# A change to a kernel

A Trainium2 kernel in raw Bass. Each change is traced through the code before it is run; then its result is given, and at the end why.

## The inputs

From the reference program:

~~~python
D_MODEL = 1024
BATCH = 1
SEQ = 256
DEPTH = 2
GRID_W = 64
CTX_LEN = 256
N_MIXERS = 4
EPS = 1e-6
ROPE_THETA = 10000.0
Q_BLOCK = 128
FNET_GROUPS = 8
FNET_GROUP_DIM = D_MODEL // FNET_GROUPS
DIFF_HEAD_DIM = 64
DIFF_HEADS = D_MODEL // (2 * DIFF_HEAD_DIM)
HGRN_EXPAND = 128
HGRN_HEADS = D_MODEL // HGRN_EXPAND
HGRN_HEAD_V = D_MODEL // HGRN_HEADS
HGRN_FORGET_DIM = HGRN_HEADS * HGRN_EXPAND
HGRN_CHUNK = 64
GQA_HEAD_DIM = 128
GQA_Q_HEADS = D_MODEL // GQA_HEAD_DIM
GQA_KV_HEADS = 2
GQA_GROUP = GQA_Q_HEADS // GQA_KV_HEADS
D_FF = -(-8 * D_MODEL // (3 * 256)) * 256
N_FNET_LAYERS = len(range(0, DEPTH, N_MIXERS))
N_DIFF_LAYERS = len(range(1, DEPTH, N_MIXERS))
N_HGRN_LAYERS = len(range(2, DEPTH, N_MIXERS))
N_GQA_LAYERS = len(range(3, DEPTH, N_MIXERS))
DEPTH_2 = 1
D_MIX = D_MODEL
D_LRU = D_MIX // 2
LRU_HEADS = 8
LRU_HEAD_DIM = D_LRU // LRU_HEADS
CONV_WIDTH = 4
LRU_C = 8.0
D_GLA = D_MIX - D_LRU
GLA_HEADS = 4
GLA_DV = D_GLA // GLA_HEADS
TOP_K = 2
def setup_inputs(seed=0):
    out = dict(first_inputs(seed))
    for name, value in second_inputs(seed + 1).items():
        if name != "x":
            out[name + "_2"] = value
    return out
def setup_inputs(seed=0):
    import zlib
    import numpy as np
    out = dict(_drawn_inputs(seed))
    spreads = {}
    factors = {'diff_q_gain': 3.458,
     'diff_k_gain': 4.78,
     'lru_br_2': 18.485,
     'lru_bi_2': 3.961,
     'gla_ba_2': 8.0,
     'b_coarse_2': 8.0,
     'b_fine_2': 8.0,
     'diff_subln_gain': 2.671}
    for name, (base, spread) in spreads.items():
        noise = np.random.default_rng([zlib.crc32(name.encode()), seed]).standard_normal(out[name].shape)
        drawn = base * np.exp(spread * noise) if base else spread * noise
        out[name] = __import__('jax').numpy.asarray(drawn.astype(out[name].dtype))
    for name, factor in factors.items():
        out[name] = (out[name] * factor).astype(out[name].dtype)
    return out
~~~

## The kernel

This version passes the check below. Parts that the changes do not touch are left out, as marked.

~~~python
import math
from contextlib import ExitStack
import numpy as np
import concourse.bass as bass
from concourse import mybir
F32 = mybir.dt.float32
F32R = mybir.dt.float32r
I32 = mybir.dt.int32
U32 = mybir.dt.uint32
ALU = mybir.AluOpType
ACT = mybir.ActivationFunctionType
AX = mybir.AxisListType.X
P = 128
D = 1024
KC = 8
L = 256
L2 = 512
# ... lines 18 to 20 left out
NP = NE // 2
EPS = 1e-6
LAM_INIT = 0.8 - 0.6 * math.exp(-0.3 * 1)
BW = 2048
# ... lines 25 to 31 left out
NCOL = 0
# ... lines 33 to 36 left out
KAT = {}
NCON = 0
# ... lines 39 to 46 stand in the diff
for _n, _k in ROPE:
    RAT[_n] = (NRO, NRO + _k)
    NRO += _k
# ... lines 50 to 53 left out
NSM = 0
# ... lines 55 to 61 left out
for _l in range(2):
    SPLIT += [("fin", _l, b) for b in range(22)] + [("fout", _l, half, kb) for half in range(2) for kb in range(6)]
    if _l == 0:
        SPLIT += [("din", b) for b in DIN] + [("dout", b) for b in range(4)]
SPLIT += [("win", b) for b in WIN] + [("wout", b) for b in range(4)]
# ... lines 67 to 78 stand in the diff
NPRE = len(STREAM)
MOE = []
# ... lines 81 to 87 left out
NBLK = len(STREAM)
# ... lines 89 to 93 left out
class Signal:
    def __init__(self, sem, events):
        self.sem, self.value, self.count, self.total = sem, {}, 0, len(events)
# ... lines 97 to 99 left out
    def at(self, *name):
        return self.sem, self.value[name]
    def up(self, *name):
        self.count += 1
        assert self.value[name] == self.count, name
        return self.sem, 1
    def end(self):
        return self.sem, self.total
class Chain:
    def __init__(self, sem):
        self.sem, self.count = sem, 0
    def up(self):
        self.count += 1
# ... lines 113 to 119 stand in the diff
            return ctx.enter_context(nc.sbuf_tensor(name, shape, dt))
        def sem(name):
            return ctx.enter_context(nc.semaphore(name))
        def signal(name, events):
            return Signal(sem(name), events)
        ring = sb("ring", [P, RING, BW])
        cols = sb("cols", [P, NCOL])
        cons = sb("cons", [P, NCON])
        small = sb("small", [P, NSM])
        wa2 = sb("wa2", [16, 256])
        xT = sb("xT", [P, KC, L2])
        rst = sb("rst", [P, 2, L2])
        tmp = sb("tmp", [P, 4, L2])
        mod = sb("mod", [P, 3, 96])
# ... lines 134 to 137 left out
        tiny = sb("tiny", [P, 256])
# ... lines 139 to 141 left out
        def own(name, shape, dt=F32):
            g = nc.sbuf_tensor(name, shape, dt)
            stage.append(g)
            return g.__enter__()
        def give_back(keep=0):
            while len(stage) > keep:
# ... lines 148 to 158 stand in the diff
        NSP = (2, 4)
        stage_sum = []
        def ffn_memory(layer):
            n = FN[layer]
            FH.append((own(f"Hh{layer}", [P, KC, n], F32R), own(f"Hl{layer}", [P, KC, n], F32R)))
# ... lines 164 to 170 left out
        AH = (own("Hh", [P, KC, L2], F32R), own("Hl", [P, KC, L2], F32R))
        A4 = own("heads4", [P, 4, 2, L], F32R)
        give_back(4)
        att = own("att", [P, 15872])
        give_back(2)
        ffn_memory(1)
        XH = (own("Hh2", [P, KC, L], F32R), own("Hl2", [P, KC, L], F32R))
        XM = (own("Mh", [P, KC, L], F32R), own("Ml", [P, KC, L], F32R))
        wls = own("wls", [P, 2, KC * 16], F32R)
        mx = own("mx", [P, 14608])
        give_back()
        hM = sb("hTm", [P, KC, L])
        Sw = sb("Sw", [P, NP, L])
# ... lines 184 to 189 left out
        bank = [twin[i // 2][:, (i % 2) * 512:(i % 2 + 1) * 512] for i in range(8)]
        def part(mem, off, *shape):
            n = int(np.prod(shape))
            v = mem[:, off:off + n]
            if len(shape) == 2:
                return v.rearrange("p (a b) -> p a b", a=shape[0])
            if len(shape) == 3:
                return v.rearrange("p (a b c) -> p a b c", a=shape[0], b=shape[1])
            return v
        def chunks(v):
            v = v.rearrange("p a b c -> p (a b c)") if len(v.shape) == 4 else v.rearrange("p a b -> p (a b)")
            return v[:, 0:KC * L2].rearrange("p (k n) -> p k n", k=KC)
        def flat(v):
            return v.rearrange("p a b -> p (a b)")
        def col(name, i=0, n=1):
            a = CAT[name][0] + i
            return cols[:, a:a + n]
# ... lines 207 to 210 left out
        def rop(name):
            return rope[:, RAT[name][0]:RAT[name][1]]
        def modcol(layer, s, chunk6, c):
            o = s * 48 + chunk6 * 8 + c
            return mod[:, layer, o:o + 1]
        eps = lcol[:, 60:61]
# ... lines 217 to 223 stand in the diff
        NORM_A = {}
        for r in range(6):
            for s in range(len(NORM_STREAMS[r])):
# ... lines 227 to 238 stand in the diff
            slot = n % RING if i < 0 else (NPRE + i % RING2) % RING if i % RING2 < RING else i % RING2
            uses[slot] = uses.get(slot, 0) + 1
# ... lines 241 to 271 left out
        s_wmm = signal("weight_products", events)
        s_cond = signal("conditions_ready", [("c0",), ("c2",)])
        s_zero = signal("cleared", [("cact",), ("eps",), ("pick",), ("lx",), ("sT",)])
        events = []
        for n, (layer, s) in enumerate(SETS):
# ... lines 277 to 281 left out
        s_arow = signal("ada_rows", [(n,) for n in range(9)])
        s_adat = signal("ada_columns", [(n,) for n in range(9)])
# ... lines 284 to 304 stand in the diff
        s_hid = signal("ffn_hidden", [(ly, k) for ly in range(2) for k in range(FC)])
        halves = [(ly, half, k) for ly in range(2) for half in range(2) for k in range(FC)]
# ... lines 307 to 380 left out
        d_wbc = signal("d_weights_wide", [(x,) for x in range(NE)])
        d_sil = signal("d_gates", [(x, f) for x in range(NE) for f in range(4)])
# ... lines 383 to 391 stand in the diff
        rotA, rotB = part(att, 8192, 2, 512), part(att, 9216, 2, 512)
        diag = part(att, 8192, 8, P)
        usq = part(att, 10240, 512)
        uy, usin, uz = (part(att, 10752 + 1024 * i, 2, 512) for i in range(3))
        WT = part(att, 10240, 6, 512)
# ... lines 397 to 401 left out
        rope = part(att, 14848, NRO)
# ... lines 403 to 461 left out
        def sync(e):
            def used(tag):
                if tag[0] == "ada":
                    signal = s_adv if tag[1] == 1 else s_adam
                    e.wait_ge(*signal.at(3 * tag[1] + tag[2], tag[3]))
# ... lines 467 to 472 stand in the diff
                    used(STREAM[n - RING])
                elif i == RING:
                    e.wait_ge(*s_mxx.end())
                elif i >= RING2:
# ... lines 477 to 484 stand in the diff
            e.dma_start(out_d, hM[:, :, 0:L]).then_inc(s_out, 16)
            e.wait_ge(s_out, 16)
        def pe(e):
            def ada_rows(n, ks):
                layer, s = SETS[n]
                for k in ks:
                    tag = ("ada", layer, s, k)
                    w = block_of(tag)
                    e.wait_ge(*landed(tag))
                    if k == 0 and n:
                        e.wait_ge(*s_arow.at(n - 1))
                    for g in range(4):
                        t = e.matmul(bank[7][32 * g:32 * g + 32, :], cact[:, 1 if layer == 2 else 0, k, :], w[:, g * 512:(g + 1) * 512],
                                     start=k == 0, stop=k == 7)
                    t.then_inc(*s_adam.up(n, k))
# ... lines 500 to 506 left out
            def ada_cols(n):
                e.wait_ge(*s_arow.at(n))
                if n:
                    e.wait_ge(*s_mod.at(n - 1, 0 if n > 6 else 1))
# ... lines 511 to 526 stand in the diff
                e.wait_ge(*s_log.at(m, 1))
                return [w[:, m % 2, 0:width(tag)].rearrange("p (k c) -> p k c", k=k) for w in (whi, wlo)]
            def mm3(out, w, x, start, stop, swap=False):
                for n, (i, j) in enumerate(((0, 0), (0, 1), (1, 0))):
# ... lines 531 to 603 stand in the diff
                        ws = parts(("fin", layer, 2 * bp + what), KC)
# ... lines 605 to 619 left out
                for half in range(2):
                    for kb in range(6):
                        kn = 4 if kb < 5 else 2
                        ws = parts(("fout", layer, half, kb), kn)
# ... lines 624 to 1068 left out
            def up(p):
                for i in range(2):
                    x = 2 * p + i
                    e.wait_ge(*d_selv.at(x))
                    e.wait_ge(*d_cta.at("comb"))
                    if p:
                        e.wait_ge(*d_hid.at(2 * p - 2, 3))
                    e.matmul(bank[4 + i][:, 0:L], selb[0:NE, :], combT[0:NE, :], start=True, stop=True).then_inc(*d_selp.up(x))
                all_tokens(p, "eg")
                all_tokens(p, "eu")
# ... lines 1079 to 1099 left out
        def act(e):
            at = [0]
            def split(upto):
                while at[0] < min(upto, 4 * len(SPLIT)):
                    m, h = divmod(at[0], 4)
                    at[0] += 1
                    w, hi, _ = quarter(m, h)
                    if h == 0:
                        e.wait_ge(*landed(SPLIT[m]))
                        if m >= 2:
                            e.wait_ge(*s_wmm.at("done", m - 2))
                    e.activation(hi, w, ACT.Copy).then_inc(*s_hi.up(m, h))
            def arow_of(i):
                e.wait_ge(*s_adam.at("rows", i))
# ... lines 1114 to 1135 stand in the diff
                            e.wait_ge(*modulated(layer, s, chunk6))
# ... lines 1137 to 1175 stand in the diff
                for bp in range(11):
                    for what in range(2):
                        split(4 * (BLK["fin", layer, 2 * bp + what] + 2))
                        for m in range(2):
                            if what == 0:
                                e.wait_ge(*s_wmm.at("fin", layer, 2 * bp, m))
# ... lines 1182 to 1186 left out
                for half in range(2):
                    pairs_done = 0
                    for kb in range(6):
                        kn = 4 if kb < 5 else 2
                        m = BLK["fout", layer, half, kb]
                        for kk in range(kn):
                            while pairs_done < min(FC, 4 * kb + kk + nsp):
# ... lines 1194 to 1196 left out
                                if k >= nsp:
                                    e.wait_ge(*s_wmm.at("fout", layer, half, k - nsp))
                                elif half:
                                    e.wait_ge(*s_wmm.at("fend", layer, 0, 3))
# ... lines 1201 to 1207 stand in the diff
            squares(2, lambda c: e.wait_ge(*s_fx.at(0, c, 1)))
            root(2)
            high(2)
            arow_of(6)
            def keep_unit(u):
                what, b, pr = UNITS[u]
                dst = (qT if what == "q" else kT)[:, 2 * b:2 * b + 2, pr * L:(pr + 1) * L]
                e.wait_ge(*s_ut.at(u))
                e.activation(dst, bank[6 + u % 2][:, :].rearrange("p (h n) -> p h n", h=2), ACT.Copy).then_inc(*s_uk.up(u))
            for u in range(12):
# ... lines 1218 to 1222 left out
                e.activation(usum[:, 8 * (u % 2):8 * (u % 2) + 8], usum[:, 8 * (u % 2):8 * (u % 2) + 8], ACT.Sqrt, bias=eps,
                             scale=1.0 / 64).then_inc(*s_uroot.up(u))
                if u >= 2:
                    keep_unit(u - 2)
            def exps(j):
# ... lines 1228 to 1230 left out
                for c in range(2):
                    t = e.activation(pbufs[j % 3][:, c, :], score_bank(j)[:, c * L2:(c + 1) * L2], ACT.Exp, bias=mneg[:, 2 * j + c:2 * j + c + 1],
                                     accum_out=esum[:, 2 * j + c:2 * j + c + 1])
# ... lines 1234 to 1415 left out
        def pool(e):
            e.memset(cact[:, :, :, :], 0.0).then_inc(*s_zero.up("cact"))
            e.memset(eps, EPS).then_inc(*s_zero.up("eps"))
# ... lines 1419 to 1422 left out
            e.memset(pick[:, 1, 2:32], 0.0).then_inc(*s_zero.up("pick"))
            at = [0]
            def split(upto):
                while at[0] < min(upto, len(SPLIT)):
                    m = at[0]
                    at[0] += 1
# ... lines 1429 to 1434 stand in the diff
            e.wait_ge(*s_tab.at("scaled"))
# ... lines 1436 to 1490 left out
        own_v = Chain(sem("dve_own"))
# ... lines 1492 to 1508 left out
        def dve(e):
            at = [0]
            def split(upto):
                while at[0] < min(upto, 4 * len(SPLIT)):
                    m, h = divmod(at[0], 4)
                    at[0] += 1
                    if h != 1:
                        w, hi, lo = quarter(m, h)
                        e.wait_ge(*s_hi.at(m, h))
                        e.tensor_tensor(lo, w, hi.bitcast(F32), ALU.subtract).then_inc(*s_lov.up(m, h))
            def mods(n):
                layer, half = SETS[n]
                e.wait_ge(*s_adat.at(n))
                pv = bank[6][:, 0:32].rearrange("p (j g s) -> p s g j", j=4, g=4)
                for s in range(1 if layer == 2 else 2):
                    o = s * 48 + half * 16
                    e.tensor_tensor(mod[:, layer, o:o + 16].rearrange("p (g j) -> p g j", g=4), pv[:, s, :, :],
                                    col(f"ada{layer}", half * 16, 16).rearrange("p (g j) -> p g j", g=4), ALU.add).then_inc(*s_mod.up(n, s))
            def weigh(p, s):
# ... lines 1528 to 1538 left out
                else:
# ... lines 1540 to 1559 stand in the diff
                e.reciprocal(rst[:, 0, 0:n], rst[:, 0, 0:n]).then_inc(*own_v.up())
                e.wait_ge(*own_v.now())
                pair = 1 <= r < 5
                def low(c):
                    layer, chunk6 = NORM_MOD[r]
                    hi, lo = NORM_DST[r]
                    for s, (a, b) in enumerate(NORM_STREAMS[r]):
                        e.wait_ge(*s_nh.at(r, c, s))
                        e.scalar_tensor_tensor(lo[:, c, a:b], NORM_SQ[r][:, c, a:b], modcol(layer, s, chunk6, c), hi[:, c, a:b].bitcast(F32),
                                               ALU.add, ALU.subtract).then_inc(*s_nl.up(r, c, s))
                for c in range(KC):
                    for s, (a, b) in enumerate(NORM_STREAMS[r]):
                        y = (hM if r == 6 else NORM_SQ[r])[:, c, a:b]
                        e.scalar_tensor_tensor(y, xT[:, c, a:b], NORM_A[r, s][:, c:c + 1], rst[:, 0, a:b], ALU.mult, ALU.mult).then_inc(*s_ny.up(r, c, s))
                    if pair and c:
                        low(c - 1)
# ... lines 1576 to 1595 stand in the diff
                e.wait_ge(*s_fna.at(c))
# ... lines 1597 to 1608 stand in the diff
                        split(4 * (BLK["fin", layer, 2 * bp + what] + 2))
                        for m in range(2):
                            if what == 1:
                                e.wait_ge(*s_wmm.at("fin", layer, 2 * bp + 1, m))
# ... lines 1613 to 1617 left out
                for half in range(2):
                    pairs_done = 0
                    for kb in range(6):
# ... lines 1621 to 1631 left out
                        if kb == 5:
                            for q in range(4):
                                c = half * 4 + q
                                e.wait_ge(*s_wmm.at("fend", layer, half, q))
                                for s in range(ns):
                                    r = slice(s * L, (s + 1) * L)
                                    e.scalar_tensor_tensor(xT[:, c, r], bank[c % 6][:, r], modcol(layer, s, 5, c), xT[:, c, r],
                                                           ALU.mult, ALU.add).then_inc(*s_fx.up(layer, c, s))
            def ada_fin(p, m):
                weigh(p, m)
                if m and p in (10, 18):
                    mods(2 + p // 8)
            def ada_fout(j, kk):
                if j < 2 and kk % 2:
                    weigh(22 + j, kk // 2)
# ... lines 1647 to 1653 stand in the diff
            lr = rop("lamrow").rearrange("p (a b) -> p a b", a=4)
            e.wait_ge(s_rope_in, 16)
            e.tensor_tensor(tiny[:, 0:64], lr[:, 0, :], lr[:, 1, :], ALU.mult).then_inc(*own_v.up())
            e.tensor_tensor(tiny[:, 64:128], lr[:, 2, :], lr[:, 3, :], ALU.mult).then_inc(*own_v.up())
            e.wait_ge(*own_v.now())
            e.tensor_reduce(lcol[:, 0:2], tiny[:, 0:128].rearrange("p (a b) -> p a b", a=2), AX, ALU.add).then_inc(*s_lam.up("sum"))
            e.tensor_scalar(sgc, col("sg"), 1.0 - LAM_INIT, None, ALU.mult).then_inc(*s_lam.up("sg"))
# ... lines 1661 to 2042 left out
        def dve_dense(e):
            def select(x):
                e.tensor_copy(selb[0:NE, :], ident[0:NE, x:x + 1].to_broadcast([NE, P])).then_inc(*d_selv.up(x))
            for p in range(NP):
# ... lines 2047 to 2051 left out
                for i in range(2):
# ... lines 2053 to 2056 left out
                    for f in range(4):
                        dst = hide[:, p % 2, i, f, :]
# ... lines 2059 to 2075 left out
        @block.tensor
        def _(e):
# ... lines 2078 to 2097 stand in the diff
    put("tri", np.triu(np.ones((P, P)), 1))
    put("iota", np.tile(np.arange(8) - 99.0, (P, 1)))
    sel = np.zeros((P, 8))
# ... lines 2101 to 2104 left out
def rotation():
# ... lines 2106 to 2109 left out
    a = a.astype(np.float64).reshape(2, P, 32).transpose(1, 0, 2)
    return np.concatenate([np.cos(a), np.cos(a)], 2), np.concatenate([-np.sin(a), np.sin(a)], 2)
def kernel(**inputs):
    import concourse.bacc as bacc
    from concourse.bass_utils import run_bass_kernel_spmd
# ... lines 2115 to 2124 stand in the diff
    def rowblock(m, r, n, h):
        return m[r * 512:r * 512 + n * P, h * 512:(h + 1) * 512].reshape(n, P, 512).transpose(1, 0, 2).reshape(P, -1)
    wblk = np.zeros((NBLK, P, BW), np.float32)
    for n, t in enumerate(STREAM):
        if t[0] == "ada":
# ... lines 2130 to 2146 left out
    cols = np.zeros((P, NCOL), np.float32)
    def put(name, a):
        cols[:, CAT[name][0]:CAT[name][1]] = np.ascontiguousarray(a).reshape(-1, P).T
# ... lines 2150 to 2167 left out
    rope = np.zeros((P, NRO), np.float32)
# ... lines 2169 to 2177 left out
    small = np.zeros((P, NSM), np.float32)
# ... lines 2179 to 2184 left out
    for name, src in (("wr", "lru_wr_2"), ("wi", "lru_wi_2")):
        a = np.zeros((P, 4, P), np.float32)
        for h in range(8):
            r = slice(64 * (h % 2), 64 * (h % 2) + 64)
# ... lines 2189 to 2197 stand in the diff
~~~

## The check

Each version is built for the chip and then run in the instruction-level simulator with its race detector on. The run must end, and the outputs must be finite and agree with the reference within bounds. A version can fail by a data race, a semaphore race, a deadlock, NaN or inf, wrong values, a read of memory that it has not written, or a refusal by the build. The simulator fills memory that was never written with NaN and refuses most reads of bytes that still belong to an earlier tile.

## Change 1, to the kernel above

~~~diff
--- before.py
+++ after.py
@@ -39,8 +39,7 @@
 for _n, _k in CONS:
     KAT[_n] = (NCON, NCON + _k)
     NCON += _k
-FOUR = [("cdsd", 256), ("cl", 512), ("nsl", 512)]
-FAT = {"cdsd": (0, 256), "cl": (256, 768), "nsl": (768, 1280)}
+NDFT = 768
 ROPE = [("lamrow", 256), ("qgain", 256), ("kgain", 256), ("cosr", 128), ("sinr", 128)]
 RAT = {}
 NRO = 0
@@ -67,12 +66,14 @@
 BLK = {t: m for m, t in enumerate(SPLIT)}
 def width(tag):
     return BW // 2 if tag[0] == "fout" and tag[3] == 5 else BW
-STREAM = [("ada", 0, s, k) for s in range(3) for k in range(8)]
+STREAM = [("ada", 0, 0, k) for k in range(8)]
 _first = BLK["fin", 0, 0]
 for _m, _t in enumerate(SPLIT):
     STREAM.append(_t)
     if 1 <= _m - _first <= 24:
         STREAM.append(("ada", 1) + divmod(_m - _first - 1, 8))
+    if _t in (("fnet", 1), ("fnet", 3)):
+        STREAM += [("ada", 0, (_t[1] + 1) // 2, k) for k in range(8)]
     for _s, _after in enumerate((("din", DIN[0]), ("fin", 1, 0), ("win", WIN[0]))):
         if _t == _after:
             STREAM += [("ada", 2, _s, k) for k in range(8)]
@@ -113,7 +114,7 @@
         return self.sem, 1
     def now(self):
         return self.sem, self.count
-def program(nc, wblk, cols_d, cons_d, small_d, wa2_d, xin_d, dft_d, rope_d, out_d):
+def program(nc, wblk, cols_d, cons_d, small_d, wa2_d, xin_d, xnat_d, dft_d, rope_d, out_d):
     ctx = ExitStack()
     with ctx:
         def sb(name, shape, dt=F32):
@@ -148,11 +149,14 @@
                 stage.pop().__exit__(None, None, None)
         whi = own("whi", [P, 2, BW], F32R)
         wlo = own("wlo", [P, 2, BW], F32R)
-        hT = own("hT", [P, KC, L2])
-        U = own("U", [P, 4, KC, 256])
-        dft = own("dft", [P, 1280])
         yh = own("yh", [P, KC, L2], F32R)
         yl = own("yl", [P, KC, L2], F32R)
+        xnat = own("xnat", [P, 4, D])
+        Z = own("Z", [P, KC, 2, 256])
+        fs = own("fs", [P, 4, 256])
+        fsum = own("fsum", [P, 2, 2, 256])
+        qsum = own("qsum", [P, 2, 2, 127])
+        dft = own("dft", [P, NDFT])
         give_back(2)
         FN = (L2, L)
         FH, FHID, FHSP, FSIL = [], [], [], []
@@ -217,7 +221,7 @@
         ident, ones = con("ident"), con("ones")
         LAT, CX = (0, L), (L, L2)
         NORM_N = (L2, L2, L2, L, L, L, L)
-        NORM_SQ = (chunks(U), chunks(FHID[0]), part(att, 0, KC, L2), chunks(FHID[1]), part(mx, 0, KC, L2), chunks(Sw), chunks(Sw))
+        NORM_SQ = (None, chunks(FHID[0]), part(att, 0, KC, L2), chunks(FHID[1]), part(mx, 0, KC, L2), chunks(Sw), chunks(Sw))
         NORM_STREAMS = ((LAT, CX), (LAT, CX), (LAT, CX), (LAT,), (LAT,), (LAT,), (LAT,))
         NORM_MOD = ((0, 0), (0, 3), (1, 0), (1, 3), (2, 0), (2, 3), None)
         NORM_GAIN = (("ng", 0), ("ng", 8), ("ng", 16), ("ng", 24), ("gmix", 0), ("gffn", 0), ("gfin", 0))
@@ -227,12 +231,13 @@
                 o = 8 * len(NORM_A)
                 NORM_A[r, s] = amod[:, o:o + 8]
         NORM_A[6, 0] = col("gfin", 0, 8)
-        NORM_DST = (hT, FH[0], AH, FH[1], XH, hM, hM)
-        SUM_BANK = (5, 5, 3, 5, 3, 5, 4)
+        NORM_DST = (None, FH[0], AH, FH[1], XH, hM, hM)
+        SUM_BANK = (None, 5, 3, 5, 3, 5, 4)
         s_ring = [sem(f"ring{i}_landed") for i in range(RING2)]
         s_cols, s_cons, s_x = sem("cols_landed"), sem("cons_landed"), sem("x_landed")
         s_dft, s_small, s_wa2, s_out = sem("dft_landed"), sem("small_landed"), sem("wa2_landed"), sem("out_stored")
         s_rope_in = sem("rope_landed")
+        s_tile = [sem(f"tile{t}_landed") for t in range(4)]
         slots, landings, uses = {}, {}, {}
         for n in range(NBLK):
             i = n - NPRE
@@ -284,21 +289,28 @@
         s_mod = signal("modulation", [(n, s) for n in range(9) for s in range(1 if n >= 6 else 2)])
         def modulated(layer, s, chunk6):
             return s_mod.at(3 * layer + chunk6 // 2, s)
-        s_sqa = signal("squares_act", [(r, c) for r in range(7) for c in range(0, KC, 2)])
-        s_sqv = signal("squares_dve", [(r, c) for r in range(7) for c in range(1, KC, 2)])
-        s_sum = signal("sums", [(r,) for r in range(7)])
-        s_root = signal("roots", [(r,) for r in range(7)])
-        triples = [(r, c, s) for r in range(7) for c in range(KC) for s in range(len(NORM_STREAMS[r]))]
+        s_sqa = signal("squares_act", [(r, c) for r in range(1, 7) for c in range(0, KC, 2)])
+        s_sqv = signal("squares_dve", [(r, c) for r in range(1, 7) for c in range(1, KC, 2)])
+        s_sum = signal("sums", [(r,) for r in range(1, 7)])
+        s_root = signal("roots", [(r,) for r in range(1, 7)])
+        triples = [(r, c, s) for r in range(1, 7) for c in range(KC) for s in range(len(NORM_STREAMS[r]))]
         s_ny = signal("normed", triples)
         s_nh = signal("normed_high", [t for t in triples if t[0] < 6])
         s_nl = signal("normed_low", [t for t in triples if 1 <= t[0] < 5])
-        BEFORE = {1: ("fnet", 3, 1), 2: ("fend", 0, 1, 3), 3: ("dout", 3), 4: ("fend", 1, 1, 3), 5: ("wout", 3)}
-        s_d1 = signal("dft_channels", [(i,) for i in range(16)])
-        s_d1a = signal("dft_channels_kept_act", [(i,) for i in range(1, 16, 2)])
-        s_d1v = signal("dft_channels_kept_dve", [(i,) for i in range(0, 16, 2)])
-        s_d2 = signal("dft_tokens", [(g,) for g in range(KC)])
-        s_d2h = signal("dft_tokens_high", [(g,) for g in range(KC)])
-        s_d2l = signal("dft_tokens_low", [(g,) for g in range(KC)])
+        BEFORE = {2: ("fend", 0, 1, 3), 3: ("dout", 3), 4: ("fend", 1, 1, 3), 5: ("wout", 3)}
+        s_xsum = signal("token_squares", [(t,) for t in range(4)])
+        s_xroot = signal("token_roots", [(0,)])
+        s_fs = signal("token_waves_scaled", [(t,) for t in range(4)])
+        s_a0 = signal("fnet_scales", [(0,)])
+        s_d1 = signal("dft_tokens", [(c,) for c in range(KC)])
+        s_za = signal("spectrum_scaled_act", [(c,) for c in range(0, KC, 2)])
+        s_zv = signal("spectrum_scaled_dve", [(c,) for c in range(1, KC, 2)])
+        s_dc = signal("spectrum_shifted", [(c,) for c in range(KC)])
+        s_d2 = signal("dft_channels", [(c,) for c in range(KC)])
+        s_d2q = signal("dft_sines_kept", [(c,) for c in range(KC)])
+        s_d2s = signal("dft_joined", [(c,) for c in range(KC)])
+        s_d2h = signal("dft_high", [(c,) for c in range(KC)])
+        s_d2l = signal("dft_low", [(c,) for c in range(KC)])
         s_fna = signal("fnet_out", [(c,) for c in range(KC)])
         s_fnx = signal("fnet_added", [(c, s) for c in range(KC) for s in range(2)])
         s_sil = signal("ffn_gates", [(ly, bp, m) for ly in range(2) for bp in range(11) for m in range(2)])
@@ -383,9 +395,18 @@
         d_hid = signal("d_hidden", [(x, f) for x in range(NE) for f in range(4)])
         d_hw = signal("d_hidden_weighted", [(x, f) for x in range(NE) for f in range(4)])
         ada_sums = [tmp.rearrange("p a n -> p (a n)"), stage_sum[0][:, :]]
-        cl = dft[:, 256:768].rearrange("p (t n) -> p t n", t=2)
-        nsl = dft[:, 768:1280].rearrange("p (t n) -> p t n", t=2)
-        cdsd = dft[:, 0:256]
+        cd, sd = dft[:, 0:P], dft[:, P:2 * P]
+        fbase = dft[:, 256:768].rearrange("p (t n) -> p t n", t=2)
+        xsq, xrec = tiny[:, 0:4], tiny[:, 4:8]
+        zflat = Z.rearrange("p c s n -> p (c s n)")
+        FIRST = (0, 1, 2, 3, 4, 5, 0, 1)
+        SECOND = (2, 3, 4, 5, 0, 1, 2, 3)
+        def cosines(c):
+            return bank[SECOND[c]][:, 0:258].rearrange("p (s n) -> p s n", s=2)
+        def sines(c):
+            return bank[SECOND[c]][:, 258:512].rearrange("p (s n) -> p s n", s=2)
+        def fnet_bank(c):
+            return bank[(c + 4) % 5]
         kT = part(att, 0, KC, L2)
         qT = part(att, 4096, KC, L)
         vt = part(att, 6144, 2, 4, 256)
@@ -467,6 +488,8 @@
                 else:
                     e.wait_ge(*s_lov.at(BLK[tag], 3))
                     e.wait_ge(*s_log.at(BLK[tag], 1))
+            for t in range(4):
+                e.dma_start(xnat[:, t, :], xnat_d[:, t, :]).then_inc(s_tile[t], 16)
             for n, tag in enumerate(STREAM):
                 i = n - NPRE
                 if n >= RING and i < RING:
@@ -477,8 +500,9 @@
                     e.wait_ge(*s_rel.at(*STREAM[n - RING2]))
                 w = width(tag)
                 e.dma_start(block_of(tag)[:, 0:w], wblk[n, :, 0:w]).then_inc(landed(tag)[0], 16)
-                if n == 7:
-                    e.dma_start(dft[:, :], dft_d).then_inc(s_dft, 16)
+                if n == 17:
+                    e.dma_start(xT[:, :, :], xin_d).then_inc(s_x, 16)
+                if n == 30:
                     e.dma_start(small[:, :], small_d).then_inc(s_small, 16)
                     e.dma_start(wa2[:, :], wa2_d).then_inc(s_wa2, 16)
             e.wait_ge(*s_ny.end())
@@ -511,16 +535,17 @@
                 for j in range(4):
                     t = e.matmul(bank[6][:, 8 * j:8 * j + 8], arow[:, j * P:(j + 1) * P], con("sel"), start=True, stop=True)
                 t.then_inc(*s_adat.up(n))
-            def sums(r):
+            def sums(r, cs=range(KC)):
                 n = NORM_N[r]
                 out = bank[SUM_BANK[r]][:, 0:n]
-                for c in range(KC):
+                for c in cs:
                     if c % 2:
                         e.wait_ge(*s_sqv.at(r, c))
                     else:
                         e.wait_ge(*s_sqa.at(r, c))
                     t = e.matmul(out, ones, NORM_SQ[r][:, c, 0:n], start=c == 0, stop=c == KC - 1)
-                t.then_inc(*s_sum.up(r))
+                if cs[-1] == KC - 1:
+                    t.then_inc(*s_sum.up(r))
             def parts(tag, k):
                 m = BLK[tag]
                 e.wait_ge(*s_lov.at(m, 3))
@@ -531,73 +556,75 @@
                     a, b = (x[i], w[j]) if swap else (w[i], x[j])
                     t = e.matmul(out, a, b, start=start and n == 0, stop=stop and n == 2)
                 return t
-            e.wait_ge(*s_cond.at("c2"))
-            e.wait_ge(s_cons, 16)
-            ada_rows(0, range(4))
-            sums(0)
-            ada_rows(0, range(4, 8))
-            ada_cols(0)
-            e.wait_ge(s_dft, 16)
-            for t4 in range(4):
-                for g2 in range(4):
-                    i = 4 * t4 + g2
-                    b = bank[i % 5]
-                    if i >= 5:
-                        if (i - 5) % 2:
-                            e.wait_ge(*s_d1a.at(i - 5))
-                        else:
-                            e.wait_ge(*s_d1v.at(i - 5))
-                    for m in range(2):
-                        g = 2 * g2 + m
-                        e.wait_ge(*s_nh.at(0, g, t4 // 2))
-                        t = e.matmul(b[:, m * 256:(m + 1) * 256], hT[:, g, t4 * P:(t4 + 1) * P], cdsd, start=True, stop=True)
-                    t.then_inc(*s_d1.up(i))
-                ada_rows(1, (2 * t4, 2 * t4 + 1))
-            for g in range(KC):
-                i = 16 + g
-                b = bank[i % 5]
-                if g < 5:
-                    if (i - 5) % 2:
-                        e.wait_ge(*s_d1a.at(i - 5))
+            def spectrum(c):
+                if c >= 6:
+                    if c % 2:
+                        e.wait_ge(*s_zv.at(c - 6))
                     else:
-                        e.wait_ge(*s_d1v.at(i - 5))
-                else:
-                    e.wait_ge(*s_d2l.at(g - 5))
+                        e.wait_ge(*s_za.at(c - 6))
                 for s in range(2):
                     for t2 in range(2):
-                        i1 = 4 * (2 * s + t2) + g // 2
-                        if i1 % 2:
-                            e.wait_ge(*s_d1a.at(i1))
-                        else:
-                            e.wait_ge(*s_d1v.at(i1))
-                        for r, f in ((0, cl), (1, nsl)):
-                            t = e.matmul(b[:, s * L:(s + 1) * L], U[:, 2 * s + t2, g, r * P:(r + 1) * P], f[:, t2, :],
-                                         start=t2 == 0 and r == 0, stop=t2 == 1 and r == 1)
-                t.then_inc(*s_d2.up(g))
-                if g == 0:
+                        if c == 0:
+                            e.wait_ge(*s_fs.at(2 * s + t2))
+                        t = e.matmul(bank[FIRST[c]][:, s * L:(s + 1) * L], xnat[:, 2 * s + t2, c * P:(c + 1) * P], fs[:, 2 * s + t2, :],
+                                     start=t2 == 0, stop=t2 == 1)
+                t.then_inc(*s_d1.up(c))
+            def channels(c):
+                e.wait_ge(*s_dc.at(c))
+                held = c + 2
+                if held < KC:
+                    if held % 2:
+                        e.wait_ge(*s_zv.at(held))
+                    else:
+                        e.wait_ge(*s_za.at(held))
+                else:
+                    e.wait_ge(*s_d2s.at(c - 6))
+                e.matmul(cosines(c), cd, Z[:, c, :, 127:256], start=True, stop=True)
+                e.matmul(sines(c), sd, Z[:, c, :, 0:127], start=True, stop=True).then_inc(*s_d2.up(c))
+            e.wait_ge(*s_cond.at("c2"))
+            spectrum(0)
+            spectrum(1)
+            ada_rows(0, range(2))
+            spectrum(2)
+            spectrum(3)
+            ada_rows(0, range(2, 4))
+            spectrum(4)
+            spectrum(5)
+            ada_rows(0, range(4, 8))
+            e.wait_ge(s_cons, 16)
+            ada_cols(0)
+            spectrum(6)
+            spectrum(7)
+            for c in range(KC):
+                channels(c)
+            MODS = {0: (1, range(3)), 1: (1, range(3, 6)), 2: (1, range(6, 8)), 4: (2, range(2)), 5: (2, range(2, 5)), 6: (2, range(5, 8))}
+            for c in range(KC):
+                b, m = c // 2, c % 2
+                ws = parts(("fnet", b), KC)
+                if c == 0:
+                    e.wait_ge(*s_d2s.at(2))
+                if c >= 5:
+                    e.wait_ge(*s_fna.at(c - 5))
+                for k in range(KC):
+                    if c == 0:
+                        e.wait_ge(*s_d2l.at(k))
+                    t = mm3(fnet_bank(c)[:, :], [w[:, k, m * P:(m + 1) * P] for w in ws], [yh[:, k, :], yl[:, k, :]], k == 0, k == KC - 1)
+                t.then_inc(*s_wmm.up("fnet", b, m))
+                if c in MODS:
+                    ada_rows(*MODS[c])
+                if c == 3:
                     ada_cols(1)
-                ada_rows(2, (g,))
+                if c == 6:
+                    sums(1, range(4))
             ada_cols(2)
-            for b in range(4):
-                ws = parts(("fnet", b), KC)
-                for m in range(2):
-                    c = 2 * b + m
-                    i = 24 + c
-                    if c < 5:
-                        e.wait_ge(*s_d2l.at(c + 3))
-                    else:
-                        e.wait_ge(*s_fna.at(c - 5))
-                    for k in range(KC):
-                        if c == 0:
-                            e.wait_ge(*s_d2l.at(k))
-                        t = mm3(bank[i % 5][:, :], [w[:, k, m * P:(m + 1) * P] for w in ws], [yh[:, k, :], yl[:, k, :]], k == 0, k == KC - 1)
-                    t.then_inc(*s_wmm.up("fnet", b, m))
+            sums(1, range(4, KC))
             def ffn(layer, around, after_chunk, after_block):
                 n = FN[layer]
                 H, hsp = FH[layer], FHSP[layer]
                 last = len(NORM_STREAMS[2 * layer + 1]) - 1
                 around(0)
-                sums(2 * layer + 1)
+                if layer:
+                    sums(2 * layer + 1)
                 around(1)
                 for bp in range(11):
                     for what in range(2):
@@ -1114,22 +1141,22 @@
                 if i:
                     e.wait_ge(*s_adat.at(i - 1))
                 e.activation(arow[:, :], bank[7][:, :], ACT.Copy).then_inc(*s_arow.up(i))
+            def square(r, c, ready):
+                n = NORM_N[r]
+                ready(c)
+                e.activation(NORM_SQ[r][:, c, 0:n], xT[:, c, 0:n], ACT.Square).then_inc(*s_sqa.up(r, c))
             def squares(r, ready):
-                n = NORM_N[r]
                 if r in BEFORE:
                     e.wait_ge(*s_wmm.at(*BEFORE[r]))
                 for c in range(0, KC, 2):
-                    ready(c)
-                    e.activation(NORM_SQ[r][:, c, 0:n], xT[:, c, 0:n], ACT.Square).then_inc(*s_sqa.up(r, c))
+                    square(r, c, ready)
             def root(r):
                 n = NORM_N[r]
                 e.wait_ge(*s_sum.at(r))
-                if r == 0:
-                    e.wait_ge(*s_zero.at("eps"))
                 e.activation(rst[:, 0, 0:n], bank[SUM_BANK[r]][:, 0:n], ACT.Sqrt, bias=eps, scale=1.0 / D).then_inc(*s_root.up(r))
             def high(r):
                 layer, chunk6 = NORM_MOD[r]
-                dst = NORM_DST[r] if r in (0, 5) else NORM_DST[r][0]
+                dst = NORM_DST[r] if r == 5 else NORM_DST[r][0]
                 for c in range(KC):
                     for s, (a, b) in enumerate(NORM_STREAMS[r]):
                         if c == 0:
@@ -1137,39 +1164,63 @@
                         e.wait_ge(*s_ny.at(r, c, s))
                         e.activation(dst[:, c, a:b], NORM_SQ[r][:, c, a:b], ACT.Identity, bias=modcol(layer, s, chunk6, c)).then_inc(*s_nh.up(r, c, s))
             e.dma_start(cols[:, :], cols_d).then_inc(s_cols, 16)
+            e.dma_start(dft[:, :], dft_d).then_inc(s_dft, 16)
             e.dma_start(cons[:, :], cons_d).then_inc(s_cons, 16)
-            e.dma_start(xT[:, :, :], xin_d).then_inc(s_x, 16)
             e.wait_ge(*s_zero.at("cact"))
             e.wait_ge(s_cols, 16)
             e.activation(cact[:, 0, :, 0:2], col("cond0", 0, 16).rearrange("p (k s) -> p k s", s=2), ACT.Silu).then_inc(*s_cond.up("c0"))
             e.activation(cact[:, 1, :, 0:1], col("cond2", 0, 8).rearrange("p (k s) -> p k s", s=1), ACT.Silu).then_inc(*s_cond.up("c2"))
-            squares(0, lambda c: e.wait_ge(s_x, 16) if c == 0 else None)
-            root(0)
+            for t in range(4):
+                e.wait_ge(s_tile[t], 16)
+                e.activation(zflat[:, t * D:(t + 1) * D], xnat[:, t, :], ACT.Square, accum_out=xsq[:, t:t + 1]).then_inc(*s_xsum.up(t))
+            e.wait_ge(*s_zero.at("eps"))
+            e.wait_ge(*s_xsum.end())
+            e.activation(xsq, xsq, ACT.Sqrt, bias=eps, scale=1.0 / D).then_inc(*s_xroot.up(0))
             arow_of(0)
-            high(0)
-            for i in range(16):
-                if i % 2:
-                    e.wait_ge(*s_d1.at(i))
-                    e.activation(U[:, i // 4, 2 * (i % 4):2 * (i % 4) + 2, :], bank[i % 5][:, :].rearrange("p (m n) -> p m n", m=2),
-                                 ACT.Copy).then_inc(*s_d1a.up(i))
-                if i == 15:
-                    arow_of(1)
-            for g in range(KC):
-                e.wait_ge(*s_d2.at(g))
-                e.activation(yh[:, g, :], bank[(16 + g) % 5][:, :], ACT.Copy).then_inc(*s_d2h.up(g))
-                if g == 7:
-                    arow_of(2)
+            def keep_sines(c):
+                e.wait_ge(*s_d2.at(c))
+                if c >= 2:
+                    e.wait_ge(*s_d2s.at(c - 2))
+                e.activation(qsum[:, c % 2, :, :], sines(c), ACT.Copy).then_inc(*s_d2q.up(c))
+            def high_fnet(c):
+                e.wait_ge(*s_d2s.at(c))
+                e.activation(yh[:, c, :], fsum[:, c % 2, :, :].rearrange("p s n -> p (s n)"), ACT.Copy).then_inc(*s_d2h.up(c))
+            e.wait_ge(*s_a0.at(0))
+            for c in range(KC):
+                if c % 2 == 0:
+                    e.wait_ge(*s_d1.at(c))
+                    for s in range(2):
+                        t = e.activation(Z[:, c, s, :], bank[FIRST[c]][:, s * L:(s + 1) * L], ACT.Copy, scale=NORM_A[0, s][:, c:c + 1])
+                    t.then_inc(*s_za.up(c))
+                if c >= 3:
+                    keep_sines(c - 3)
+                if c >= 4:
+                    high_fnet(c - 4)
+                if c == 6:
+                    split(4)
+            for c in range(5, KC):
+                keep_sines(c)
+                high_fnet(c - 1)
+            high_fnet(KC - 1)
             for c in range(KC):
                 if c % 2 == 0:
                     split(4 * (c // 2 + 2))
                 e.wait_ge(*s_wmm.at("fnet", c // 2, c % 2))
                 if c >= 4:
                     e.wait_ge(*s_fnx.at(c - 4, 1))
-                e.activation(tmp[:, c % 4, :], bank[(24 + c) % 5][:, :], ACT.Identity, bias=col("fb", c)).then_inc(*s_fna.up(c))
+                e.activation(tmp[:, c % 4, :], fnet_bank(c)[:, :], ACT.Identity, bias=col("fb", c)).then_inc(*s_fna.up(c))
+                if c == 2:
+                    arow_of(1)
+                if c == 6:
+                    arow_of(2)
+                if c >= 4:
+                    for a in {4: (0,), 5: (2,), 6: (), 7: (4, 6)}[c]:
+                        square(1, a, lambda a: e.wait_ge(*s_fnx.at(a, 1)))
             def ffn(layer, ready, after_norm, after_fin, after_block):
                 n = FN[layer]
                 hid, hsp, sil = FHID[layer], FHSP[layer], FSIL[layer]
-                squares(2 * layer + 1, ready)
+                if layer:
+                    squares(2 * layer + 1, ready)
                 root(2 * layer + 1)
                 high(2 * layer + 1)
                 after_norm()
@@ -1201,7 +1252,7 @@
                                 e.activation(hsp[:, k % nsp, 0, 0:n], hid[:, k, 0:n], ACT.Copy).then_inc(*s_hph.up(layer, half, k))
                             split(4 * (m + 1) + (kk + 1) * (4 // kn))
                         after_block(6 * half + kb)
-            ffn(0, lambda c: [e.wait_ge(*s_fnx.at(c, s)) for s in (1,)], lambda: None,
+            ffn(0, None, lambda: None,
                 lambda p: arow_of(2 + p // 8) if p in (8, 16) else None, lambda j: arow_of(5) if j == 2 else None)
             e.wait_ge(*s_wmm.at(*BEFORE[2]))
             e.dma_start(rope, rope_d).then_inc(s_rope_in, 16)
@@ -1429,6 +1480,11 @@
                     w, hi, lo = quarter(m, 1)
                     e.wait_ge(*s_hi.at(m, 1))
                     e.tensor_tensor(lo, w, hi.bitcast(F32), ALU.subtract).then_inc(*s_log.up(m, 1))
+            for c in range(KC):
+                e.wait_ge(*s_d2h.at(c))
+                e.tensor_tensor(yl[:, c, :], fsum[:, c % 2, :, :].rearrange("p s n -> p (s n)"), yh[:, c, :].bitcast(F32), ALU.subtract).then_inc(*s_d2l.up(c))
+                if c == 4:
+                    split(1)
             split(BLK["din", 0] + 1)
             e.wait_ge(s_rope_in, 16)
             e.tensor_scalar(rop("qgain"), rop("qgain"), 0.125, None, ALU.mult).then_inc(*s_tab.up("scaled"))
@@ -1540,20 +1596,26 @@
                     t = e.scalar_tensor_tensor(ada_sums[s], w, c, ada_sums[s], ALU.mult, ALU.add)
                 if s:
                     t.then_inc(*s_adv.up(n, k))
+            def square(r, c, ready):
+                n = NORM_N[r]
+                ready(c)
+                e.tensor_tensor(NORM_SQ[r][:, c, 0:n], xT[:, c, 0:n], xT[:, c, 0:n], ALU.mult).then_inc(*s_sqv.up(r, c))
             def squares(r, ready):
-                n = NORM_N[r]
                 if r in BEFORE:
                     e.wait_ge(*s_wmm.at(*BEFORE[r]))
                 for c in range(1, KC, 2):
-                    ready(c)
-                    e.tensor_tensor(NORM_SQ[r][:, c, 0:n], xT[:, c, 0:n], xT[:, c, 0:n], ALU.mult).then_inc(*s_sqv.up(r, c))
+                    square(r, c, ready)
             def gains(r):
                 layer, chunk6 = NORM_MOD[r]
                 name, o = NORM_GAIN[r]
                 for s in range(len(NORM_STREAMS[r])):
                     e.wait_ge(*modulated(layer, s, chunk6 + 1))
                     m = mod[:, layer, s * 48 + chunk6 * 8 + 8:s * 48 + chunk6 * 8 + 16]
-                    e.scalar_tensor_tensor(NORM_A[r, s], m, 1.0, col(name, o, 8), ALU.add, ALU.mult).then_inc(*own_v.up())
+                    t = e.scalar_tensor_tensor(NORM_A[r, s], m, 1.0, col(name, o, 8), ALU.add, ALU.mult)
+                    if r:
+                        t.then_inc(*own_v.up())
+                if r == 0:
+                    t.then_inc(*s_a0.up(0))
             def normed(r):
                 n = NORM_N[r]
                 e.wait_ge(*s_root.at(r))
@@ -1576,20 +1638,43 @@
                 if pair:
                     low(KC - 1)
             e.wait_ge(s_cols, 16)
-            squares(0, lambda c: e.wait_ge(s_x, 16) if c == 1 else None)
+            e.wait_ge(s_dft, 16)
+            e.wait_ge(*s_xroot.at(0))
+            e.reciprocal(xrec, xsq).then_inc(*own_v.up())
+            e.wait_ge(*own_v.now())
+            for t in range(4):
+                e.tensor_scalar(fs[:, t, :], fbase[:, t % 2, :], xrec[:, t:t + 1], None, ALU.mult).then_inc(*s_fs.up(t))
             mods(0)
             gains(0)
-            normed(0)
-            for i in range(16):
-                if i % 2 == 0:
-                    e.wait_ge(*s_d1.at(i))
-                    e.tensor_copy(U[:, i // 4, 2 * (i % 4):2 * (i % 4) + 2, :], bank[i % 5][:, :].rearrange("p (m n) -> p m n", m=2)).then_inc(*s_d1v.up(i))
-            for g in range(KC):
-                e.wait_ge(*s_d2h.at(g))
-                e.tensor_tensor(yl[:, g, :], bank[(16 + g) % 5][:, :], yh[:, g, :].bitcast(F32), ALU.subtract).then_inc(*s_d2l.up(g))
-                if g == 0:
-                    mods(1)
-            mods(2)
+            def join(c):
+                out, p, q = fsum[:, c % 2, :, :], cosines(c), qsum[:, c % 2, :, :]
+                e.wait_ge(*s_d2q.at(c))
+                if c >= 2:
+                    e.wait_ge(*s_d2l.at(c - 2))
+                e.tensor_copy(out[:, :, 0:129:128], p[:, :, 0:129:128])
+                e.tensor_tensor(out[:, :, 1:128], p[:, :, 1:128], q, ALU.subtract)
+                e.tensor_tensor(out[:, :, 129:256], p[:, :, 1:128][:, :, ::-1], q[:, :, ::-1], ALU.add).then_inc(*s_d2s.up(c))
+            e.wait_ge(*s_a0.at(0))
+            for c in range(KC):
+                if c % 2:
+                    e.wait_ge(*s_d1.at(c))
+                    for s in range(2):
+                        t = e.tensor_scalar(Z[:, c, s, :], bank[FIRST[c]][:, s * L:(s + 1) * L], NORM_A[0, s][:, c:c + 1], None, ALU.mult)
+                    t.then_inc(*s_zv.up(c))
+                    e.wait_ge(*s_zv.at(c))
+                else:
+                    e.wait_ge(*s_za.at(c))
+                shift = mod[:, 0, :].rearrange("p (s x) -> p s x", s=2)[:, :, c:c + 1]
+                e.scalar_tensor_tensor(Z[:, c, :, 127:128], shift, math.sqrt(2.0), Z[:, c, :, 127:128], ALU.mult, ALU.add).then_inc(*s_dc.up(c))
+                if c >= 3:
+                    join(c - 3)
+                if c == 6:
+                    split(4)
+            for c in range(5, KC):
+                join(c)
+            split(8)
+            mods(1)
+            e.wait_ge(s_x, 16)
             for c in range(KC):
                 if c % 2 == 0:
                     split(4 * (c // 2 + 2))
@@ -1597,12 +1682,16 @@
                 for s in range(2):
                     r = slice(s * L, (s + 1) * L)
                     e.scalar_tensor_tensor(xT[:, c, r], tmp[:, c % 4, r], modcol(0, s, 2, c), xT[:, c, r], ALU.mult, ALU.add).then_inc(*s_fnx.up(c, s))
+                if c % 2:
+                    square(1, c, lambda c: e.wait_ge(*s_fnx.at(c, 1)))
+            mods(2)
             def ffn(layer, ready, after_fin, after_k):
                 n = FN[layer]
                 ns = n // L
                 hid, hsp, sil = FHID[layer], FHSP[layer], FSIL[layer]
                 gains(2 * layer + 1)
-                squares(2 * layer + 1, ready)
+                if layer:
+                    squares(2 * layer + 1, ready)
                 normed(2 * layer + 1)
                 for bp in range(11):
                     for what in range(2):
@@ -1647,7 +1736,7 @@
                 if (j, kk) == (5, 0):
                     mods(5)
             e.wait_ge(*s_zero.at("cact"))
-            ffn(0, lambda c: e.wait_ge(*s_fnx.at(c, 1)), ada_fin, ada_fout)
+            ffn(0, None, ada_fin, ada_fout)
             gains(2)
             squares(2, lambda c: e.wait_ge(*s_fx.at(0, c, 1)))
             normed(2)
@@ -2078,20 +2167,16 @@
             pe(e)
 def constants():
     f = np.zeros((P, NCON), np.float32)
-    dft = np.zeros((P, 1280), np.float32)
     def put(name, a):
-        m, at = (dft, FAT[name]) if name in FAT else (f, KAT[name])
-        m[:, at[0]:at[1]] = np.asarray(a, np.float64).reshape(P, -1)
+        f[:, KAT[name][0]:KAT[name][1]] = np.asarray(a, np.float64).reshape(P, -1)
     put("ident", np.eye(P))
     j = np.arange(P)
     ang = 2 * np.pi * (np.outer(j, j) % P) / P
-    put("cdsd", np.concatenate([np.cos(ang), np.sin(ang)], 1))
-    l = np.arange(L)
-    ang = 2 * np.pi * (np.outer(l, l) % L) / L
+    n = np.arange(L)[:, None]
     s = 1.0 / math.sqrt(L * P)
-    tile = lambda a: a.reshape(2, P, L).transpose(1, 0, 2)
-    put("cl", tile(np.cos(ang) * s))
-    put("nsl", tile(-np.sin(ang) * s))
+    wave = lambda f, k: f(2 * np.pi * (n * k[None] % L) / L) * s
+    waves = np.concatenate([wave(np.sin, np.arange(1, 128)), wave(np.cos, np.arange(129))], 1)
+    dft = np.concatenate([np.cos(ang), np.sin(ang), waves.reshape(2, P, 256).transpose(1, 0, 2).reshape(P, -1)], 1).astype(np.float32)
     put("ones", np.ones((P, P)))
     put("causal", np.kron(np.eye(2), np.triu(np.ones((64, 64)))))
     put("slot", np.tile(np.arange(64), (P, 1)))
@@ -2115,10 +2200,10 @@
     w = {k: np.asarray(v) for k, v in inputs.items()}
     nc = bacc.Bacc("TRN2", target_bir_lowering=False, num_devices=1)
     shapes = {"wblk": (NBLK, P, BW), "cols": (P, NCOL), "cons": (P, NCON), "small": (P, NSM), "wa2": (16, 256),
-              "xin": (P, KC, L2), "dft": (P, 1280), "rope": (P, NRO)}
+              "xin": (P, KC, L2), "xnat": (P, 4, D), "dft": (P, NDFT), "rope": (P, NRO)}
     ap = {k: nc.dram_tensor("in_" + k, s, F32, kind="ExternalInput").ap() for k, s in shapes.items()}
     out = nc.dram_tensor("out_0", (P, KC, L), F32, kind="ExternalOutput").ap()
-    program(nc, ap["wblk"], ap["cols"], ap["cons"], ap["small"], ap["wa2"], ap["xin"], ap["dft"], ap["rope"], out)
+    program(nc, ap["wblk"], ap["cols"], ap["cons"], ap["small"], ap["wa2"], ap["xin"], ap["xnat"], ap["dft"], ap["rope"], out)
     def colblock(m, b):
         k = m.shape[0] // P
         return m[:, b * 256:(b + 1) * 256].reshape(k, P, 256).transpose(1, 0, 2).reshape(P, -1)
@@ -2189,9 +2274,11 @@
             a[r, h // 2, r] = w[src][0, h]
         puts(name, a.reshape(P, -1))
     cons, dft = constants()
-    xin = np.concatenate([w["x"][0].reshape(L, KC, P), w["ctx"][0].reshape(L, KC, P)], 0).transpose(2, 1, 0)
+    tokens = np.concatenate([w["x"][0], w["ctx"][0]], 0)
+    xin = tokens.reshape(L2, KC, P).transpose(2, 1, 0)
+    xnat = tokens.reshape(4, P, D).transpose(1, 0, 2)
     arrays = {"in_wblk": wblk, "in_cols": cols, "in_cons": cons, "in_dft": dft, "in_rope": rope, "in_small": small,
-              "in_wa2": np.ascontiguousarray(w["gla_wa2_2"][0]), "in_xin": np.ascontiguousarray(xin)}
+              "in_wa2": np.ascontiguousarray(w["gla_wa2_2"][0]), "in_xin": np.ascontiguousarray(xin), "in_xnat": np.ascontiguousarray(xnat)}
     r = run_bass_kernel_spmd(nc, [arrays], core_ids=[0])
     got = r.results[0]["out_0"]
     return np.ascontiguousarray(got.transpose(2, 1, 0).reshape(1, L, D))
~~~

### Trace

1. The hunks, in order.
- Tables: `FOUR`/`FAT` become `NDFT = 768`. `STREAM` now puts ada set 1 after `("fnet", 1)` and set 2 after `("fnet", 3)`. `xnat_d` is added.
- Memory: `hT` and `U` go; `yh`, `yl` come first; `xnat`, `Z`, `fs`, `fsum`, `qsum` and a smaller `dft` follow.
- Norm 0 leaves the tables, `BEFORE[1]` is dropped, and new signals appear (`s_xsum` to `s_d2l`).
- sync: four `xnat` loads, `xT` at n=17, `small` at n=30.
- PE: `spectrum`, `channels`, reordered `ada_rows`/`ada_cols`, and `sums(1)` in two halves.
- ACT: token squares, `Z` scaling, `keep_sines`, `high_fnet`, early squares of norm 1.
- pool: writes `yl`. DVE: `fs`, `join`, the shift, and moved `mods(1)` and `mods(2)`.
- Host: new waves and arrays.

2. Space. The removed staging per partition is hT 16 + U 32 + dft 5 KiB. The new staging is xnat 16 + Z 16 + fs 4 + fsum 4 + qsum 2 + dft 3 KiB. It shrinks, so no sum is needed.

3. Are the values right? `waves` holds sin k=1..127 at columns 0..126 and cos k=0..128 at 127..255. `Z[:, c, :, 127:256]` gives 2×129 = 258 columns, and the sines give 2×127 = 254 into 258:512, which fills 512. Join: `out[k] = p[k] - q[k-1]`, and `out[129]` takes p[127] + q[126], which is k=127 mirrored at 256−127. The shift contributes 256/sqrt(256·128) = sqrt(2) at cos k=0, column 127, as written. Token tile 2s+t2 meets `fbase[t%2]` with the same partition order. The mathematics closes.

4. PSUM banks. FIRST is 0..5,0,1. `spectrum(6)` reuses bank 0 after `s_za.at(0)`, and `spectrum(7)` reuses bank 1 after `s_zv.at(1)`. `channels(0)` uses bank 2 after za(2), `channels(4)` bank 0 after za(6), and `channels(6)` bank 2 after `s_d2s.at(0)`. ACT reads `sines(c)` first, and DVE reads the same bank only after `s_d2q.at(c)`, so the two readers do not collide. The fnet banks are 4,0,1,2,3,4,0,1; at c=0 PE waits `s_d2l` for every k, so every join is over. `sums(1)` uses bank 5, last used by `channels(3)`. The two `start=True` matmuls in one bank are each complete in one instruction, so the Trainium skill's PSUM page on cleared bits does no harm here.

5. Do the double buffers hold? `fsum[c % 2]` is rewritten after `s_d2l.at(c - 2)`, and pool's read follows ACT's through `s_d2h`. `qsum` is rewritten after `s_d2s.at(c - 2)`. Both close. `Z` as scratch for squares: 4×1024 = 4096 floats, all written before `s_xsum.end()`, which precedes `s_xroot` and every later writer.

6. Does FHID overlap live bytes now that `BEFORE[1]` is gone? `ffn_memory(0)` first takes Hh and Hl, 16 KiB each, exactly where `yh`, `yl` lie after `give_back(2)`. FHID's later lines are left out, but anything past those 32 KiB covers xnat, Z and the like, all finished before `s_wmm("fnet", 0, 0)`. Early squares therefore touch dead memory.

7. Deadlock? ACT c=3 waits d2(0): PE needs dc(0) and za(2), both earlier. ACT c=4 `high_fnet(0)` needs join(0), at DVE c=3. DVE c=6 `split(4)` needs ACT's split at c=6, after join(2). ACT's late `keep_sines(5)` needs zv(7), which DVE gives at c=7 before join(4). For fnet: DVE `split(8)`, then `mods(1)` waits adat(1), from PE after c=3; PE c=0..3 need only blocks 0 and 1, split already. ACT `arow_of(1)` at c=2 needs rows from PE c=2. PE c=6 `sums(1, range(4))` needs ACT's square(1,2) at its c=5 and DVE's square(1,3), neither needing PE c=7. No cycle is seen.

8. Same-engine reads on DVE. The VectorE page of the Trainium skill says the DRAIN does not make a read after a write by the same engine safe, and a semaphore removes the stale read. The reciprocal is followed by `e.wait_ge(*own_v.now())`. Odd `Z` is followed by `e.wait_ge(*s_zv.at(c))`, even by za(c). `gains(0)` waits `modulated(0, s, 1)`, which also covers the shift, since `mods(0)` writes columns 0..15 of each half. NORM_A is read after `s_a0`. The three writes of `join` are disjoint with no mutual reads, and the increment sits on the last of an in-order queue. These close.

9. `mods(1)` and the residual. It is SETS[1], half 1 of layer 0 (the gain waits index `3 * layer + chunk6 // 2`), so it writes `mod[:, 0, s*48+16 : s*48+32]`, with `.then_inc(*s_mod.up(n, s))`. What follows on DVE is `e.wait_ge(s_x, 16)`; at c=0 `split(8)`, already done; `e.wait_ge(*s_fna.at(c))`; then `e.scalar_tensor_tensor(xT[:, c, r], tmp[:, c % 4, r], modcol(0, s, 2, c), ...)`. `modcol(0, 0, 2, 0)` is `mod[:, 0, 16]` and `modcol(0, 1, 2, 0)` is `mod[:, 0, 64]`, both just written by DVE. Does any of these waits imply that `s_mod` (1, s) was raised?

10. `s_x` is a DMA load. `s_fna.at(0)` is raised by ACT after `s_wmm("fnet", 0, 0)`, PE's c=0. PE reaches `ada_cols(1)` only after c=3, so fna(0) precedes mods(1) and cannot order its writes. The first PE wait on `s_mod.at(1, 1)` is in `ada_cols(2)`, now after the whole c loop.

11. The old code: `ada_cols(2)` stood before the fnet matmuls, and it waits `s_mod.at(1, 1)`; then matmul, `s_wmm`, `s_fna` carried that order back to DVE. Its residual loop therefore was ordered with no wait of its own. The move of `ada_cols(2)` and `mods(1)` removed that path, and no own wait was added such as step 8 found at every other place.

12. How far does it reach? At c=0 both s read unordered bytes, on every schedule, since the missing edge is in the program. For s=0 one DVE instruction (the s=1 add) lies between, so timing may give right numbers; a detector that goes by semaphores reports it regardless.

13. Remaining places. `mods(2)` feeds `gains(1)`, which waits `modulated(0, s, 4)`. xT squares wait `s_fnx`. `cd`/`sd` reach PE through DVE's `s_dft` wait and `s_dc`. `con("sel")` has `s_cons`. The reversed slices `[:, :, ::-1]` are a unit negative step, a form VectorE admits; whether the builder takes the slice is not printed, a small risk.

14. Weighed: the unordered read of `mod` by the residual right after `mods(1)` is certain in the program, ahead of any possible build refusal over the reversed slice. The forecast is a data race on `mod` in SBUF, between two VectorE instructions.

Verdict before the run: it fails with a data race (chance of passing: 10 in 100).

### Result

The version failed with a data race.

~~~text
RaceCondition: Single-core race (core 0)
READ(mod) without proper synchronization with prior op WRITE(mod) which is DVE instruction #56, but this READ is only synchronized with DVE instructions through #55.
Prior Instruction I-3159 : DVE TensorTensor wait:S[ada_columns]>=2 out=[dt.float32@mod_set+16:[[288, 128], [1, 16]]] in=[dt.float32@twin3_set:[[1024, 128], [2, 4], [8, 4]], dt.float32@cols_set+16:[[268, 128], [1, 16]]] op=AluOpType.add  update:S[modulation]++1
Current Instruction I-3163 : DVE TensorScalarPtr wait:S[fnet_out]>=1 out=[dt.float32@xT_set:[[4096, 128], [1, 256]]] in=[dt.float32@tmp_set:[[2048, 128], [1, 256]], dt.float32@mod_set+16:[[288, 128], [1, 1]], dt.float32@xT_set:[[4096, 128], [1, 256]]] op0=AluOpType.mult reverse0=False op1=AluOpType.add reverse1=False apply_transpose=False is_tensor_scalar_addr=False is_scalar_tensor_tensor=True is_tensor_tensor_scan=False negate_second_output=False  update:S[fnet_added]++1
~~~

## Trying a fix

Steps 9 to 11 found it: I-3159, DVE #56, is the s=0 write of `mods(1)` at `mod_set+16`. I-3163 reads that word through `modcol(0, 0, 2, 0)`, and its `fnet_out` wait reaches only #55. The residual needs a wait for `s_mod` (1, 1), covering both streams.

~~~diff
--- before.py
+++ after.py
@@ -1675,4 +1675,5 @@
             split(8)
             mods(1)
+            e.wait_ge(*s_mod.at(1, 1))
             e.wait_ge(s_x, 16)
             for c in range(KC):
~~~

The wait asks for count 4 of `s_mod`, raised by the second add of `mods(1)` just before it, so both halves of set 1 are ordered before every residual read. The later increments of `mods(2)` follow the wait on the same engine. It needs no new event and cannot deadlock. The remaining risk is a fault hidden behind this one, in the early squares, the left-out ring lines or the new transform's values. Chance of passing: 87 in 100.

The patched version passed the check.

The run confirms that the added wait orders both writes of `mods(1)` before the residual and that no other fault shows in the check; the patched version was not run on a chip. The patch cures the fault. One sentence of the try needs a correction: the message puts the read's order through #55, but the `fnet_out` wait alone does not reach that far. By the printed lines it reaches the last `join`, DVE #52; #53 to #55 are the subtractions of `split(8)`, which the wait of `mods(1)` for `ada_columns` covers, since PE waits for `s_lov` of block 1 before `ada_cols(1)`. No printed line shows the same slip elsewhere.

## Why change 1 failed

The rule comes from the message and the VectorE page: DRAIN does not make a same-engine read-after-write safe, so the reader needs an explicit drain or a wait, directly or through another engine, for a count that the write or a later VectorE compute instruction raises on completion. Before the change, `ada_cols(2)` stood ahead of the fnet matmuls, and its wait reached DVE through `s_wmm` and `s_fna`.

On a chip (not run) the outcome is unclear: that page measured stale reads between consecutive ops and says one intervening DVE op removes them. For s=0 the s=1 add intervenes; for s=1 the s=0 residual does.

The trace in hindsight. Steps 9 to 11 decided it. Step 12 stops at c=0, but the residual of c=1 lacked the order too: the first later wait of DVE on its own work is `s_fnx.at(1, 1)` in `square(1, 1)`. Step 7's "PE c=0..3 need only blocks 0 and 1, split already" holds for the shares of ACT and DVE, since DVE's `split(8)` waits ACT's `s_hi` and precedes `mods(1)`; the pool engine's quarter of block 1 comes from its `split(BLK["din", 0] + 1)`, which for that block waits only `s_hi.at(1, 1)`, so no cycle follows. The pass settles step 13's doubt about `[:, :, ::-1]`: the build took the slice, and the patched version keeps it. Step 6 leaned on the left-out FHID lines; the pass settles that within the check. The trace named no second fault.

To carry over. When a block holding a semaphore wait moves to a later place on one engine, check which accesses on other engines, or on the writer's own engine, were ordered through that wait, here VectorE's residual read of `mod` after `mods(1)`.
